# Deferred write-back of the FFN hidden operands, and staggered reloads of the residual rows at the start of the down projection

A Trainium2 kernel in Tile, reviewed for correctness before it was run.

## The reference

~~~python
import math
import jax, jax.numpy as jnp
from jax import lax
import numpy as np
D_MODEL = 1024
BATCH = 1
SEQ = 1024
DEPTH = 1
CHUNK = 64
HEAD_DIM = 64
N_HEADS_A = 8
N_HEADS_B = 8
WIDTH_A = N_HEADS_A * HEAD_DIM
WIDTH_B = N_HEADS_B * HEAD_DIM
LEFT_CHUNKS = 8
BAND = (LEFT_CHUNKS + 1) * CHUNK
REL_CLIP = 256
N_REL = 2 * REL_CLIP + 1
SB_BLOCK = 128
D_FF = -(-8 * D_MODEL // (3 * 256)) * 256
IN_COLS = 3 * WIDTH_A + 3 * WIDTH_B + 2 * D_MODEL
DEEPNORM_ALPHA = (2 * DEPTH) ** 0.25
DEEPNORM_BETA = (8 * DEPTH) ** -0.25
LN_EPS = 1e-5
kernel_name = "hybrid_chunk_relbias_stickbreaking_deepnorm"
def layer_norm(x, g, b):
    xf = x.astype(jnp.float32)
    mu = jnp.mean(xf, axis=-1, keepdims=True)
    var = jnp.mean(jnp.square(xf - mu), axis=-1, keepdims=True)
    y = (xf - mu) * lax.rsqrt(var + LN_EPS) * g.astype(jnp.float32) + b.astype(jnp.float32)
    return y.astype(x.dtype)
def chunk_band_attention(q, k, v, rel_bias):
    B, S, H, dh = q.shape
    nc = S // CHUNK
    qc = q.reshape(B, nc, CHUNK, H, dh)
    pad = ((0, 0), (LEFT_CHUNKS * CHUNK, 0), (0, 0), (0, 0))
    kp = jnp.pad(k, pad).reshape(B, nc + LEFT_CHUNKS, CHUNK, H, dh)
    vp = jnp.pad(v, pad).reshape(B, nc + LEFT_CHUNKS, CHUNK, H, dh)
    kb = jnp.concatenate([kp[:, j:j + nc] for j in range(LEFT_CHUNKS + 1)], axis=2)
    vb = jnp.concatenate([vp[:, j:j + nc] for j in range(LEFT_CHUNKS + 1)], axis=2)
    scores = jnp.einsum('bcqhd,bckhd->bhcqk', qc, kb).astype(jnp.float32) / math.sqrt(dh)
    i = jnp.arange(CHUNK)[:, None]
    p = jnp.arange(BAND)[None, :]
    dist = LEFT_CHUNKS * CHUNK + i - p
    idx = jnp.clip(dist, -REL_CLIP, REL_CLIP) + REL_CLIP
    bias = rel_bias.astype(jnp.float32)[:, idx]
    valid = (jnp.arange(nc)[:, None] + jnp.arange(BAND)[None, :] // CHUNK - LEFT_CHUNKS) >= 0
    scores = scores + bias[None, :, None, :, :]
    scores = jnp.where(valid[None, None, :, None, :], scores, -jnp.inf)
    probs = jax.nn.softmax(scores, axis=-1).astype(v.dtype)
    out = jnp.einsum('bhcqk,bckhd->bcqhd', probs, vb)
    return out.reshape(B, S, H * dh)
def stick_breaking_attention(q, k, v):
    B, S, H, dh = q.shape
    nb = S // SB_BLOCK
    scale = 1.0 / math.sqrt(dh)
    qb = q.reshape(B, nb, SB_BLOCK, H, dh).transpose(1, 0, 2, 3, 4)
    key_pos = jnp.arange(S)
    def one_block(args):
        q_blk, blk = args
        z = jnp.einsum('bqhd,bshd->bhqs', q_blk, k).astype(jnp.float32) * scale
        t = blk * SB_BLOCK + jnp.arange(SB_BLOCK)
        causal = (key_pos[None, :] < t[:, None])[None, None]
        log_keep = jnp.where(causal, jax.nn.log_sigmoid(-z), 0.0)
        suffix = lax.cumsum(log_keep, axis=3, reverse=True) - log_keep
        log_w = jnp.where(causal, jax.nn.log_sigmoid(z) + suffix, -jnp.inf)
        w = jnp.exp(log_w).astype(v.dtype)
        return jnp.einsum('bhqs,bshd->bqhd', w, v)
    out = lax.map(one_block, (qb, jnp.arange(nb)))
    return out.transpose(1, 0, 2, 3, 4).reshape(B, S, H * dh)
def setup_inputs(seed: int = 0) -> dict:
    key = jax.random.key(seed)
    ks = jax.random.split(key, 16)
    D = D_MODEL
    x = jax.random.normal(ks[0], (BATCH, SEQ, D), jnp.float32)
    w_in = jax.random.normal(ks[1], (DEPTH, D, IN_COLS), jnp.float32) * D ** -0.5
    col_scale = jnp.concatenate([
        jnp.ones((2 * WIDTH_A,)), jnp.full((WIDTH_A,), DEEPNORM_BETA),
        jnp.ones((2 * WIDTH_B,)), jnp.full((WIDTH_B,), DEEPNORM_BETA),
        jnp.ones((2 * D,))]).astype(jnp.float32)
    w_in = w_in * col_scale
    b_gate = 0.01 * jax.random.normal(ks[2], (DEPTH, 2 * D), jnp.float32)
    rel_bias = 0.1 * jax.random.normal(ks[3], (DEPTH, N_HEADS_A, N_REL), jnp.float32)
    w_proj_a = jax.random.normal(ks[4], (DEPTH, WIDTH_A, D), jnp.float32) * WIDTH_A ** -0.5
    w_proj_b = jax.random.normal(ks[5], (DEPTH, WIDTH_B, D), jnp.float32) * WIDTH_B ** -0.5
    w_out = jax.random.normal(ks[6], (DEPTH, D, D), jnp.float32) * (D ** -0.5 * DEEPNORM_BETA)
    ln1_g = 1.0 + 0.02 * jax.random.normal(ks[7], (DEPTH, D), jnp.float32)
    ln1_b = 0.02 * jax.random.normal(ks[8], (DEPTH, D), jnp.float32)
    w_ffn_in = jax.random.normal(ks[9], (DEPTH, D, 2 * D_FF), jnp.float32) * D ** -0.5
    w_ffn_out = jax.random.normal(ks[10], (DEPTH, D_FF, D), jnp.float32) * (D_FF ** -0.5 * DEEPNORM_BETA)
    ln2_g = 1.0 + 0.02 * jax.random.normal(ks[11], (DEPTH, D), jnp.float32)
    ln2_b = 0.02 * jax.random.normal(ks[12], (DEPTH, D), jnp.float32)
    return {"x": x, "w_in": w_in, "b_gate": b_gate, "rel_bias": rel_bias,
            "w_proj_a": w_proj_a, "w_proj_b": w_proj_b, "w_out": w_out,
            "ln1_g": ln1_g, "ln1_b": ln1_b, "w_ffn_in": w_ffn_in,
            "w_ffn_out": w_ffn_out, "ln2_g": ln2_g, "ln2_b": ln2_b}
def reference(x, w_in, b_gate, rel_bias, w_proj_a, w_proj_b, w_out,
              ln1_g, ln1_b, w_ffn_in, w_ffn_out, ln2_g, ln2_b):
    B, S, D = x.shape
    split_pts = np.cumsum([WIDTH_A, WIDTH_A, WIDTH_A, WIDTH_B, WIDTH_B, WIDTH_B, D]).tolist()
    for l in range(DEPTH):
        h = x @ w_in[l]
        qa, ka, va, qb, kb, vb, ga, gb = jnp.split(h, split_pts, axis=-1)
        heads_a = lambda t: t.reshape(B, S, N_HEADS_A, HEAD_DIM)
        heads_b = lambda t: t.reshape(B, S, N_HEADS_B, HEAD_DIM)
        y_a = chunk_band_attention(heads_a(qa), heads_a(ka), heads_a(va), rel_bias[l]) @ w_proj_a[l]
        y_b = stick_breaking_attention(heads_b(qb), heads_b(kb), heads_b(vb)) @ w_proj_b[l]
        gate_a = jax.nn.sigmoid(ga + b_gate[l, :D])
        gate_b = jax.nn.sigmoid(gb + b_gate[l, D:])
        mix = (gate_a * y_a + gate_b * y_b) @ w_out[l]
        x = layer_norm(DEEPNORM_ALPHA * x + mix, ln1_g[l], ln1_b[l])
        gu = x @ w_ffn_in[l]
        g, u = jnp.split(gu, 2, axis=-1)
        ffn = (jax.nn.silu(g) * u) @ w_ffn_out[l]
        x = layer_norm(DEEPNORM_ALPHA * x + ffn, ln2_g[l], ln2_b[l])
    return x
_drawn_inputs = setup_inputs
def setup_inputs(seed=0):
    import zlib
    import numpy as np
    out = dict(_drawn_inputs(seed))
    spreads = {}
    factors = {'b_gate': 64.0,
     'rel_bias': 8.0,
     'w_proj_a': 3.309,
     'ln1_g': 2.749,
     'ln1_b': 2.86,
     'ln2_g': 7.991,
     'ln2_b': 8.159}
    for name, (base, spread) in spreads.items():
        noise = np.random.default_rng([zlib.crc32(name.encode()), seed]).standard_normal(out[name].shape)
        drawn = base * np.exp(spread * noise) if base else spread * noise
        out[name] = __import__('jax').numpy.asarray(drawn.astype(out[name].dtype))
    for name, factor in factors.items():
        out[name] = (out[name] * factor).astype(out[name].dtype)
    return out
~~~

## The kernel before

This version passed the check below.

~~~python
from contextlib import ExitStack
import numpy as np
import concourse.bacc as _bacc
import concourse.bass as bass
import concourse.tile as tile
from concourse import bass_utils, mybir
from concourse.masks import make_identity
from concourse._compat import with_exitstack
F32 = mybir.dt.float32
F32R = mybir.dt.float32r
AF = mybir.ActivationFunctionType
ALU = mybir.AluOpType
PSUM = bass.MemoryType.PSUM
DRAM = bass.MemoryType.DRAM
P = 128
S = 1024
D = 1024
KT = D // P
DH = 64
N_PAIR = 4
N_REL = 513
D_FF = 2816
NF = D_FF // P
NP2 = NF // 2
ORDER = (5, 1, 3, 6, 2, 7, 4)
ALPHA = 2.0 ** 0.25
EPS = 1e-5
BIG = 1e30
HW = 512
LO, HI = slice(0, HW), slice(HW, 2 * HW)
LAG = 2
LEAD = (5, 6, 6, 7, 8, 8, 9, 10, 10, 11, 12, 13)
FILL = (30.0, 66.0)
SLOTS = dict(bw=9, pt=4, yt=3, qs=2, kh=2, kl=2, v=2, gt=3, kp=4, op=8, xt=16)
BANKS = dict(mm=2, sc=2, tr=3, pv=1)
@with_exitstack
def hybrid_trunk_kernel(ctx: ExitStack, tc, x, xt, w_in, b_gate, rel_bias, w_proj,
                        w_out, ln1_g, ln1_b, w_ffn_in, w_ffn_out, ln2_g, ln2_b, out):
    nc = tc.nc
    cst = ctx.enter_context(tc.tile_pool(name="cst", bufs=1))
    sml = ctx.enter_context(tc.tile_pool(name="sml", bufs=4))
    ps = ctx.enter_context(tc.tile_pool(name="ps", bufs=1, space=PSUM))
    dr = ctx.enter_context(tc.tile_pool(name="dr", bufs=1, space=DRAM))
    pool = ctx.enter_context(tc.tile_pool(name="slots", bufs=1))
    def slot(tag, name, dtype=F32):
        return pool.tile([P, 1024], dtype, tag=tag, name=name, bufs=SLOTS[tag])
    turn_of = {}
    def cycle(tags, name, dtype=F32):
        turn_of[tags] = turn_of.get(tags, -1) + 1
        return slot(tags[turn_of[tags] % len(tags)], name, dtype)
    QKV = ("qs", "kh", "kl", "v")
    def bank(tag, name):
        return ps.tile([P, HW], F32, tag=tag, name=name, bufs=BANKS[tag])
    def dram(name, n):
        return [dr.tile([P, 1024], F32, name=f"{name}{i}") for i in range(n)]
    mm = nc.tensor.matmul
    tr = nc.tensor.transpose
    dma = nc.sync.dma_start
    ident = cst.tile([P, P], F32, name="ident")
    make_identity(nc, ident)
    neghalf = cst.tile([P, 1], F32, name="neghalf")
    nc.gpsimd.memset(neghalf, -0.5)
    bg = cst.tile([P, 16], F32, name="bg")
    q_dr = [dr.tile([2 * P, S], F32, name=f"q_dr{i}") for i in range(8)]
    k_dr = [dr.tile([2 * P, S], F32, name=f"k_dr{i}") for i in range(8)]
    v_dr = dram("v_dr", 16)
    y_dr = dram("y_dr", 8)
    g_dr = dram("g_dr", 16)
    m_dr = dram("m_dr", 8)
    x1_dr = dram("x1_dr", 8)
    left_dr = {(p, i): dr.tile([P, 1024 if p == 4 else HW], F32, name=f"left_dr{p}_{i}")
               for i in range(NP2) for p in ORDER}
    rel_dr = dr.tile([8, 896], F32, name="rel_dr")
    def split(dst_h, dst_l, src):
        nc.scalar.copy(dst_h, src)
        nc.vector.tensor_tensor(dst_l, src, dst_h.bitcast(F32), ALU.subtract)
    def mm3(acc, pairs):
        n = len(pairs)
        i = 0
        for lh, ll, rh, rl in pairs:
            mm(acc, lh, rh, start=(i == 0), stop=False)
            mm(acc, lh, rl, start=False, stop=False)
            i += 1
            mm(acc, ll, rh, start=False, stop=(i == n))
    def prep_left(W, nm, src, tag="op"):
        L = W["L"] = slot("gt", f"wL{nm}")
        dma(L, src)
        W["hl"] = split_w(L, f"wl{nm}", tag)
    def split_w(raw, nm, tag):
        h = slot(tag, f"{nm}h", F32R)
        l = slot(tag, f"{nm}l", F32R)
        split(h, l, raw)
        return h, l
    def prep_right(W, nm, src, tag, tag_a=None):
        sub = ALU.subtract
        L = W["L"]
        R = W["R"] = slot("gt", f"wR{nm}")
        dma(R, src)
        ta = slot("kp", f"ta{nm}")
        tb = slot("kp", f"tb{nm}")
        nc.vector.tensor_tensor(ta[:, LO], R[:, LO], L[:, LO], sub)
        nc.vector.tensor_tensor(tb[:, LO], R[:, HI], ta[:, LO], sub)
        nc.vector.tensor_tensor(tb[:, HI], L[:, HI], tb[:, LO], sub)
        W["hb"] = split_w(tb, f"wb{nm}", tag)
        nc.vector.tensor_tensor(ta[:, HI], R[:, HI], R[:, LO], sub)
        W["ha"] = split_w(ta, f"wa{nm}", tag_a or tag)
    def prep_last(W, nm, tag):
        c = slot(tag, f"wc{nm}", F32R)
        split(c[:, LO], c[:, HI], W["R"][:, HI])
        W["c"] = c
    def product(acc, W, ops, p, first):
        if p == 3:
            wh, wl = W["c"][:, LO], W["c"][:, HI]
        else:
            key, half = {1: ("hl", LO), 2: ("hl", HI), 5: ("ha", LO), 7: ("ha", HI),
                         6: ("hb", LO), 4: ("hb", HI)}[p]
            wh, wl = W[key][0][:, half], W[key][1][:, half]
        for kt in range(4):
            ks = slice(kt * P, (kt + 1) * P)
            rh, rl = ops[p][kt]
            for i, (lw, rx) in enumerate(((wh, rh), (wh, rl), (wl, rh))):
                mm(acc, lw[:, ks], rx, start=(first and kt == i == 0),
                   stop=(kt == 3 and i == 2), skip_group_check=not first)
    def pair_steps(nm, W, ops, c, done, xtag="mm"):
        st = {}
        def begin(key, tag, p):
            st[key] = bank(tag, f"{key}{nm}")
            product(st[key], W, ops, p, True)
        def add(dst, src):
            nc.vector.tensor_tensor(dst, src, dst, ALU.add)
        def p1():
            begin("sx", xtag, 1)
            nc.scalar.copy(c("11"), st["sx"])
        def p2():
            begin("sy", "sc", 2)
            add(c("11"), st["sy"])
            done("11", None)
        def p6():
            product(st["sx"], W, ops, 6, False)
            nc.scalar.copy(c("12"), st["sx"])
        def p5():
            begin("sz", "sc", 5)
            nc.scalar.copy(c("22"), st["sz"])
        def p7():
            product(st["sx"], W, ops, 7, False)
            add(c("22"), st["sx"])
            done("22", None)
        def p3():
            product(st["sz"], W, ops, 3, False)
            add(c("12"), st["sz"])
            done("12", None)
        def p4():
            product(st["sx"], W, ops, 4, False)
            done("21", st["sx"])
        return [p1, p2, p6, p5, p7, p3, p4]
    work = []
    for br in range(2):
        for i in range(4):
            work.append(("qk", br * 4 + i, br * 12 + i, br * 12 + 4 + i))
            if i % 2:
                work.append(("v", br * 4 + i - 1, br * 12 + 8 + i - 1, br * 12 + 8 + i))
    N_GATE = 2
    work += [("g", j, 24 + j, 32 + j) for j in range(N_GATE)]
    Wa = [dict() for _ in work]
    def left(i):
        prep_left(Wa[i], f"p{i}", w_in[work[i][2]])
    def right(i):
        prep_right(Wa[i], f"p{i}", w_in[work[i][3]], "op")
        prep_last(Wa[i], f"p{i}", "kp")
    sops = {}
    s_tags = iter(["bw"] * 9 + ["pt"] * 4 + ["yt"] * 3)
    for kt in range(4):
        for nm in ("s24", "s13"):
            sops[nm, kt] = tuple(slot(next(s_tags), f"{nm}{p}{kt}", F32R) for p in "hl")
    order_k = [0, 4, 1, 5, 2, 6, 3, 7]
    xraw = [None] * KT
    for k in order_k:
        xraw[k] = cycle(QKV, f"xraw{k}")
    left(0)
    for k in order_k:
        dma(xraw[k][:, LO], xt[k * P:(k + 1) * P, LO])
    xh = [slot("xt", f"xh{k}", F32R) for k in range(KT)]
    xl = [slot("xt", f"xl{k}", F32R) for k in range(KT)]
    for k in order_k:
        split(xh[k][:, LO], xl[k][:, LO], xraw[k][:, LO])
    R0 = slot("gt", "wRp0")
    dma(R0, w_in[work[0][3]])
    Wa[0]["hr"] = split_w(R0, "wrp0", "op")
    for k in order_k[:2]:
        dma(xraw[k][:, HI], xt[k * P:(k + 1) * P, HI])
    left(1)
    for k in order_k[2:]:
        dma(xraw[k][:, HI], xt[k * P:(k + 1) * P, HI])
    for k in order_k:
        split(xh[k][:, HI], xl[k][:, HI], xraw[k][:, HI])
    for kt in range(4):
        a, b = xraw[kt], xraw[kt + 4]
        s13 = slot("kp", f"s13_{kt}")
        s24 = slot("kp", f"s24_{kt}")
        nc.vector.tensor_tensor(s13[:, LO], a[:, HI], b[:, HI], ALU.add)
        nc.vector.tensor_tensor(s24[:, LO], s13[:, LO], a[:, LO], ALU.subtract)
        nc.vector.tensor_tensor(s24[:, HI], b[:, LO], s24[:, LO], ALU.subtract)
        nc.vector.tensor_tensor(s13[:, HI], a[:, LO], a[:, HI], ALU.subtract)
        for src, nm in ((s24, "s24"), (s13, "s13")):
            split(*sops[nm, kt], src)
    def s_op(nm, half):
        return [tuple(t[:, half] for t in sops[nm, kt]) for kt in range(4)]
    ops_x = {1: [(xh[k][:, LO], xl[k][:, LO]) for k in range(4)],
             2: [(xh[k][:, LO], xl[k][:, LO]) for k in range(4, 8)],
             4: [(xh[k][:, HI], xl[k][:, HI]) for k in range(4, 8)],
             5: s_op("s13", LO), 7: s_op("s13", HI), 6: s_op("s24", LO), 3: s_op("s24", HI)}
    def small_inputs():
        rel_sb = cycle(QKV, "rel_sb")[0:8, 0:896]
        rel_in = cycle(QKV, "rel_in")[0:8, 0:N_REL]
        dma(rel_in, rel_bias)
        nc.vector.tensor_copy(rel_sb[:, 383:896], rel_in[:, ::-1])
        nc.vector.tensor_copy(rel_sb[:, 0:383], rel_in[:, 512:513].to_broadcast([8, 383]))
        dma(rel_dr, rel_sb)
        dma(bg, b_gate)
    def store_hl(d, hi, lo):
        for h in range(2):
            rows = slice(h * DH, (h + 1) * DH)
            dma(d[h * P:h * P + DH], hi[rows].bitcast(F32))
            dma(d[h * P + DH:(h + 1) * P], lo[rows])
    def project_plain(i):
        W, pair = Wa[i], work[i][1]
        accs = {}
        for half in (LO, HI):
            for side, key in enumerate(("hl", "hr")):
                tag = "pv" if side and half == HI else "tr"
                acc = accs[side, half.start] = bank(tag, f"plain{side}_{half.start}")
                wh, wl = W[key]
                mm3(acc, [(wh[:, k * P:(k + 1) * P], wl[:, k * P:(k + 1) * P],
                           xh[k][:, half], xl[k][:, half]) for k in (0, 4, 1, 5, 2, 6, 3, 7)])
        def take():
            for side, (scale, d) in enumerate(((-0.125, q_dr), (1.0, k_dr))):
                h = cycle(QKV, f"hi{side}_{i}", F32R)
                t = cycle(QKV, f"lo{side}_{i}")
                for half in (LO, HI):
                    acc = accs[side, half.start]
                    nc.scalar.activation(h[:, half], acc, AF.Copy, scale=scale)
                    nc.vector.scalar_tensor_tensor(t[:, half], acc, scale,
                                                   h[:, half].bitcast(F32),
                                                   ALU.mult, ALU.subtract)
                store_hl(d[pair], h, t)
        return take
    def project(i):
        kind, pair = work[i][:2]
        tl = {}
        def tile_of(side):
            if side not in tl:
                tl[side] = cycle(QKV, f"c{side}_{i}")
            return tl[side]
        def c(name):
            return tile_of(name[1])[:, (LO, HI)[int(name[0]) - 1]]
        def out_qk(side):
            scale = (-0.125 if pair < 4 else 0.125) if side == "1" else 1.0
            t = tl[side]
            h = cycle(QKV, f"hi{side}_{i}", F32R)
            nc.scalar.activation(h, t, AF.Copy, scale=scale)
            nc.vector.scalar_tensor_tensor(t, t, scale, h.bitcast(F32), ALU.mult, ALU.subtract)
            d = (q_dr, k_dr)[side == "2"]
            store_hl(d[pair], h, t)
        def out_v(side):
            pr = pair + int(side) - 1
            vs = [cycle(QKV, f"v{pr}_{h}", F32R).rearrange("p (t c) -> p t c", t=8)
                  for h in range(2)]
            for hf in range(2):
                tp = bank("tr", f"vtp{pr}_{hf}")
                for j in range(4):
                    o = hf * HW + j * P
                    tr(tp[:, j * P:(j + 1) * P], tl[side][:, o:o + P], ident)
                t3 = tp.rearrange("p (t c) -> p t c", t=4)
                ts_ = slice(4 * hf, 4 * hf + 4)
                for h in range(2):
                    split(vs[h][:, ts_, 0:DH], vs[h][:, ts_, DH:P],
                          t3[:, :, h * DH:(h + 1) * DH])
            for h in range(2):
                dma(v_dr[2 * pr + h].rearrange("p (t c) -> p t c", t=8), vs[h].bitcast(F32))
        def out_g(side):
            dma(g_dr[2 * pair + int(side) - 1], tl[side])
        out = dict(qk=out_qk, v=out_v, g=out_g)[kind]
        def done(name, acc):
            if name == "21":
                nc.scalar.copy(c("21"), acc)
                out("1")
            elif name == "12":
                out("2")
        return pair_steps(f"p{i}", Wa[i], ops_x, c, done)
    def run_pairs(steps, left, right, also=lambda i: None, first=2):
        n = len(steps)
        for j in range(first):
            steps[j][0]()
            steps[j][1]()
        for i in range(n):
            rest = steps[i][2:] if i < first else steps[i]
            for j, p in enumerate(rest):
                p()
                if j == 0 and i + 1 < n:
                    right(i + 1)
                if j == 1 and i + 2 < n:
                    left(i + 2)
            also(i)
    def load_w(srcs, name, raw, hl, lo_eng):
        r = raw(f"wr_{name}")
        hi = hl(f"wh_{name}", F32R)
        lo = hl(f"wl_{name}", F32R)
        srcs = srcs if isinstance(srcs, list) else [(slice(0, 1024), srcs)]
        for cs, src in srcs:
            dma(r[:, cs], src)
        nc.scalar.copy(hi, r)
        lo_eng.tensor_tensor(lo, r, hi.bitcast(F32), ALU.subtract)
        return hi, lo
    def of(tag):
        return lambda name, dtype=F32: slot(tag, name, dtype)
    def load_gate(i, lo_eng):
        return load_w(w_in[24 + (i % 2) * 8 + i // 2], f"g{i}", of("op"), of("op"), lo_eng)
    def gate(i, w):
        gt = slot("gt", f"gate{i}")
        for hf, cs in enumerate((LO, HI)):
            acc = bank("mm", f"gps{i}_{hf}")
            for k in range(KT):
                ks = slice(k * P, (k + 1) * P)
                for j, (lw, rx) in enumerate(((w[0], xh), (w[0], xl), (w[1], xh))):
                    mm(acc, lw[:, ks], rx[k][:, cs], start=(k == j == 0),
                       stop=(k == KT - 1 and j == 2))
                    yield 1.0
            nc.scalar.copy(gt[:, cs], acc)
        dma(g_dr[i], gt)
    left(2)
    take = project_plain(0)
    right(1)
    take()
    run_pairs([project(i) for i in range(1, len(work))], lambda i: left(i + 1) if i > 1 else None,
              lambda i: right(i + 1), lambda i: small_inputs() if i == 2 else None)
    first_gate = 2 * N_GATE
    first_w = load_gate(first_gate, nc.vector)
    def load_qk(hd):
        i, h = hd["i"], hd["h"]
        n = 2 * i + h
        q, k = (d[i][h * P:(h + 1) * P] for d in (q_dr, k_dr))
        for key, part in (("qs", None), ("kh", 0), ("kl", DH)):
            t = hd[key] = slot(key, f"{key}{n}", F32R)
            if part is None:
                dma(t.bitcast(F32), q)
            else:
                for half in (slice(0, DH), slice(DH, P)):
                    dma(t[half].bitcast(F32), k[part:part + DH])
        if hd["br"] == 0:
            hd["bias"] = rel_bias_tile(hd["n"])
    def load_v(hd):
        n = 2 * hd["i"] + hd["h"]
        t = slot("v", f"v{n}", F32R)
        dma(t.bitcast(F32), v_dr[n])
        hd["v"] = t.rearrange("p (t c) -> p t c", t=8)
    def scores(name, hd, b, c0, n):
        q = hd["qs"][:, b * P:(b + 1) * P]
        ksl = slice(b * P + c0, b * P + c0 + n)
        sc = bank("sc", name)
        mm(sc[:, 0:n], q, hd["kh"][:, ksl], start=True, stop=False)
        mm(sc[:, 0:n], q, hd["kl"][:, ksl], start=False, stop=True)
        return sc
    def weight_tiles(nm, g):
        if g == 0:
            return [slot("bw", f"w_{nm}_{i}") for i in range(4)]
        t = [slot("bw", f"w_{nm}_{i}") for i in range(2)]
        return [t[0][:, 0:512], t[0][:, 512:896], t[1][:, 0:256], t[1][:, 256:384]]
    def rel_bias_tile(head):
        braw = slot("kp", f"braw{head}")
        src = rel_dr[head:head + 1, 0:640]
        dma(braw[:, 0:640],
            bass.AP(tensor=src.tensor, offset=src.offset, ap=[[1, P], [1, 640]]))
        bias = slot("kp", f"bias{head}")
        nc.scalar.activation(bias[:, 0:640], braw[:, 0:640][:, ::-1], AF.Copy, scale=-1.0)
        nc.gpsimd.memset(bias[0:DH, 576:640], BIG)
        nc.gpsimd.memset(bias[DH:P, 0:DH], BIG)
        return bias
    def soft_block(hd, b, s):
        nm = f"a{hd['n']}_{b}"
        bias = hd["bias"]
        w = min(5, 8 - b) * P
        st = sml.tile([P, 4], F32, name=f"st_{nm}", tag="st", bufs=8)
        cuts = [(0, 320), (320, 320)] if w == 640 else [(0, w)]
        for i, (c0, n) in enumerate(cuts):
            sc = scores(f"sc_{nm}_{i}", hd, b, c0, n)
            nc.vector.tensor_tensor_reduce(
                out=s[:, c0:c0 + n], in0=sc[:, 0:n], in1=bias[:, c0:c0 + n],
                op0=ALU.add, op1=ALU.min, scale=1.0,
                scalar=(3.0e38 if i == 0 else st[:, 0:1]), accum_out=st[:, i:i + 1])
        m = len(cuts) - 1
        nc.scalar.activation(s[:, 0:w], s[:, 0:w], AF.Exp, bias=st[:, m:m + 1],
                             scale=-1.0, accum_out=st[:, 2:3])
        nc.vector.reciprocal(st[:, 3:4], st[:, 2:3])
        nc.gpsimd.tensor_scalar(s[:, 0:w], s[:, 0:w], st[:, 3:4], 0.0, ALU.mult, ALU.add)
    aside = []
    def ident_ps():
        if not aside:
            aside.append(bank("tr", "ident_ps"))
            nc.vector.memset(aside[0], 0.0)
            nc.vector.tensor_copy(aside[0][:, 0:P], ident)
        return aside[0]
    def stick_block(hd, b, be):
        nm = f"b{hd['n']}_{b}"
        w = (8 - b) * P
        kp = slot("kp", f"kp_{nm}")
        nc.gpsimd.memset(be[:, 0:1], 0.0)
        c1 = max((4 - b) * P, 320)
        cuts = [(0, c1), (c1, w - c1)] if b < 4 else [(0, w)]
        for c0, n in cuts:
            sc = scores(f"sc_{nm}_{c0}", hd, b, c0, n)
            e = c0 + n
            m0 = max(c0, 1)
            nc.scalar.activation(kp[:, c0:e], sc[:, 0:n], AF.Sigmoid, scale=-1.0)
            nc.scalar.activation(be[:, m0:e], sc[:, m0 - c0:n], AF.Sigmoid)
            if c0 == 0:
                nc.vector.tensor_tensor_scan(kp[:, 0:P], kp[:, 0:P], ident_ps()[:, 0:P], 0.0,
                                             ALU.mult, ALU.add)
            s0 = max(c0, P)
            if s0 < e:
                nc.vector.tensor_tensor_scan(kp[:, s0:e], kp[:, s0:e], ident_ps()[:, 0:e - s0],
                                             kp[:, s0 - 1:s0], ALU.mult, ALU.bypass)
            nc.gpsimd.tensor_tensor(be[:, m0:e], be[:, m0:e], kp[:, m0 - 1:e - 1], ALU.mult)
    def value_steps(hd, g, wt):
        br, h = hd["br"], hd["h"]
        reach = (4, 8)[br]
        q0 = 4 * g
        nm = f"{'ab'[br]}{hd['n']}_{g}"
        pv = []
        kbs = [4, 5, 6, 7, 3, 2, 1, 0] if g == 0 else [7, 6, 5, 4]
        steps = []
        for i, kb in enumerate(kbs):
            lo_q = max(q0, kb - reach)
            hi_q = min(q0 + 3, kb)
            n = (hi_q - lo_q + 1) * P
            pts = []
            def turn(kb=kb, lo_q=lo_q, hi_q=hi_q, n=n, pts=pts):
                tp = bank("tr", f"tp_{nm}_{kb}")
                for qb in range(lo_q, hi_q + 1):
                    tr(tp[:, (qb - lo_q) * P:(qb - lo_q + 1) * P],
                       wt[qb - q0][:, (kb - qb) * P:(kb - qb + 1) * P], ident)
                pt = slot("pt", f"pt_{nm}_{kb}", F32R)
                split(pt[:, 0:n], pt[:, HW:HW + n], tp[:, 0:n])
                pts.append(pt)
            def mult(i=i, kb=kb, lo_q=lo_q, n=n, pts=pts):
                v = hd["v"]
                if i == 0:
                    pv.append(bank("pv", f"pv_{nm}"))
                last = i == len(kbs) - 1
                cs = slice((lo_q - q0) * P, (lo_q - q0) * P + n)
                pt = pts[0]
                mm(pv[0][:, cs], v[:, kb, :], pt[:, 0:n], start=(i == 0), stop=False)
                mm(pv[0][:, cs], v[:, kb, :], pt[:, HW:HW + n], start=False, stop=last)
                if last:
                    yt = hd["yt"]()
                    r = slice(h * DH, (h + 1) * DH)
                    gs = slice(g * HW, (g + 1) * HW)
                    both, cs = (yt, gs) if h == 0 else (slot("yt", f"yv_{nm}"), LO)
                    nc.scalar.copy(both[:, cs], pv[0])
                    nc.vector.tensor_tensor(yt[r, gs], both[0:DH, cs], both[DH:P, cs], ALU.add)
                    if h == 1 and g == 1 and hd["i"] < 7:
                        dma(y_dr[hd["i"]], yt)
            steps.append((turn, mult, i == 0))
        return steps
    def fill_all():
        w = first_w
        for i in range(first_gate, 16):
            nxt = load_gate(i + 1, nc.gpsimd) if i < 15 else load_proj(0, 0, "op", nc.gpsimd)
            yield from gate(i, w)
            w = nxt
        for i in range(4):
            reload_y(i, nc.gpsimd)
        for cc in range(4):
            nxt = load_proj(0, cc + 1, "op", nc.gpsimd) if cc < 3 else None
            if cc < 3:
                reload_y(4 + cc, nc.gpsimd)
            for j in range(2):
                c = 2 * cc + j
                t = slot("gt", f"gA{c}")
                reload_gate(t, c, 0)
                for hf, cs in enumerate((LO, HI)):
                    acc = bank("mm", f"yAps{c}_{hf}")
                    for k in range(4):
                        ks = slice(j * HW + k * P, j * HW + (k + 1) * P)
                        for n, (lw, rx) in enumerate(((w[0], yh), (w[0], yl), (w[1], yh))):
                            mm(acc, lw[:, ks], rx[k][:, cs], start=(k == n == 0),
                               stop=(k == 3 and n == 2))
                            yield 1.0
                    nc.vector.tensor_tensor(t[:, cs], acc, t[:, cs], ALU.mult)
                if c < KEEP:
                    dma(m_dr[c], t)
                else:
                    kept[c] = t
            w = nxt
    def load_proj(br, cc, raw, eng):
        return load_w([(cs, w_proj[2 * cc + j][:, br * HW:(br + 1) * HW])
                       for j, cs in enumerate((LO, HI))], f"y{br}_{cc}", of(raw), of("op"), eng)
    KEEP, kept = 5, {}
    yh, yl = [None] * 8, [None] * 8
    def reload_y(i, eng):
        raw = slot("op", f"yraw{i}")
        dma(raw, y_dr[i])
        yh[i] = slot("xt", f"yh{i}", F32R)
        yl[i] = slot("xt", f"yl{i}", F32R)
        nc.scalar.copy(yh[i], raw)
        eng.tensor_tensor(yl[i], raw, yh[i].bitcast(F32), ALU.subtract)
    def reload_gate(t, c, br):
        dma(t, g_dr[2 * c + br])
        col = br * 8 + c
        nc.scalar.activation(t, t, AF.Sigmoid, bias=bg[:, col:col + 1])
    fill = fill_all()
    state = dict(t=0.0, done=False)
    def fill_until(t):
        while state["t"] < t and not state["done"]:
            try:
                state["t"] += next(fill)
            except StopIteration:
                state["done"] = True
    heads = []
    last_yt = []
    for i in range(8):
        ytile = []
        def yt_of(i=i, ytile=ytile):
            if not ytile:
                ytile.append(slot("yt", f"yt{i}"))
                last_yt[:] = ytile
            return ytile[0]
        for h in range(2):
            heads.append(dict(br=i // 4, h=h, n=(i % 4) * 2 + h, yt=yt_of, i=i))
    wunits, vsteps = [], []
    for hd in heads:
        for g in range(2):
            box = []
            for j in range(4):
                def unit(hd=hd, g=g, j=j, box=box):
                    if j == 0:
                        box.extend(weight_tiles(f"{'ab'[hd['br']]}{hd['n']}_{g}", g))
                    (soft_block, stick_block)[hd["br"]](hd, 4 * g + j, box[j])
                wunits.append(unit)
            for st in range(8 - 4 * g):
                vsteps.append((hd, g, st, box))
    wi = 0
    pend = []
    steps_of = {}
    nhead = 12
    goal = 0.0
    load_qk(heads[0])
    load_v(heads[0])
    for si, (hd, g, st, box) in enumerate(vsteps):
        hidx, pos = si // nhead, si % nhead
        if hidx < 15 and pos == 1:
            load_qk(heads[hidx + 1])
        if hidx < 15 and pos == 4:
            load_v(heads[hidx + 1])
        while wi < min(hidx * 8 + LEAD[pos], len(wunits)):
            wunits[wi]()
            wi += 1
        if st == 0:
            steps_of[(hidx, g)] = value_steps(hd, g, box)
        turn, mult, begins = steps_of[(hidx, g)][st]
        turn()
        last = goal
        goal += FILL[hd["br"]] / nhead
        fill_until(0.5 * (last + goal))
        pend.append((mult, begins))
        if len(pend) > LAG:
            m_, begins = pend.pop(0)
            if begins:
                fill_until(goal)
            m_()
        fill_until(goal)
    for m_, _ in pend:
        m_()
    yh[7], yl[7] = slot("xt", "yh7", F32R), slot("xt", "yl7", F32R)
    split(yh[7], yl[7], last_yt[0])
    fill_until(1e9)
    mh, ml = [], []
    for c in range(8):
        m_slot = of("bw") if c < 4 else lambda name, dtype: cycle(QKV, name, dtype)
        mh.append(m_slot(f"mh{c}", F32R))
        ml.append(m_slot(f"ml{c}", F32R))
    acc_t = [slot(tag, f"acc{tt}") for tt, tag in enumerate(["pt"] * 4 + ["yt"] * 3 + ["bw"])]
    for n, c in enumerate((6, 7, 5, 4, 0, 1, 2, 3)):
        if n % 2 == 0:
            w = load_proj(1, c // 2, "op", nc.vector)
        gB = slot("kp", f"gB{c}")
        reload_gate(gB, c, 1)
        if c in kept:
            mA = kept[c]
        else:
            mA = slot("op", f"mA{c}")
            dma(mA, m_dr[c])
        for hf, cs in enumerate((LO, HI)):
            acc = bank("sc", f"yBps{c}_{hf}")
            mm3(acc, [(w[0][:, ks], w[1][:, ks], yh[4 + k][:, cs], yl[4 + k][:, cs])
                      for k, ks in ((k, slice((c % 2) * HW + k * P, (c % 2) * HW + (k + 1) * P))
                                    for k in range(4))])
            nc.vector.tensor_tensor(gB[:, cs], acc, gB[:, cs], ALU.mult)
            nc.vector.tensor_tensor(mA[:, cs], gB[:, cs], mA[:, cs], ALU.add)
            split(mh[c][:, cs], ml[c][:, cs], mA[:, cs])
    def bcast(src, t):
        dma(t, bass.AP(tensor=src.tensor, offset=src.offset, ap=[[0, P], [1, D]]))
        return t
    def layer_norm(t, g, b, name, quick, done=lambda cs: None):
        st = sml.tile([P, 12], F32, name=f"bn_{name}", tag="bn")
        mv = sml.tile([P, 3], F32, name=f"mv_{name}", tag="mv")
        for hf in range(2):
            nc.vector.bn_stats(st[:, 6 * hf:6 * hf + 6], t[:, hf * HW:(hf + 1) * HW])
        nc.vector.bn_aggr(mv[:, 0:2], st)
        nc.vector.tensor_scalar(mv[:, 2:3], mv[:, 1:2], EPS, None, ALU.add)
        nc.gpsimd.tensor_tensor(mv[:, 2:3], mv[:, 2:3], neghalf, ALU.pow)
        nc.vector.scalar_tensor_tensor(t, t, mv[:, 0:1], g, ALU.subtract, ALU.mult)
        if quick:
            for cs in (LO, HI):
                nc.vector.scalar_tensor_tensor(t[:, cs], t[:, cs], mv[:, 2:3], b[:, cs],
                                               ALU.mult, ALU.add)
                done(cs)
        else:
            nc.scalar.activation(t, t, AF.Copy, scale=mv[:, 2:3])
            nc.gpsimd.tensor_tensor(t, t, b, ALU.add)
            done(slice(0, D))
    ops_1 = {p: [] for p in range(1, 8)}
    x1raw = []
    def x1_operands(hf, acc_t):
        for kt in range(4):
            tps = []
            for k in (kt, kt + 4):
                tp = bank("tr", f"x1ps{hf}_{k}")
                for j in range(4):
                    tr(tp[:, j * P:(j + 1) * P], acc_t[4 * hf + j][:, k * P:(k + 1) * P], ident)
                tps.append(tp)
            if hf == 0:
                raw = slot("op", f"x1raw{kt}")
                for i in range(2):
                    o = slot("xt", f"x1A1{i}_{kt}", F32R)
                    split(o[:, LO], o[:, HI], tps[i])
                    nc.scalar.copy(raw[:, (LO, HI)[i]], tps[i])
                    ops_1[1 + i].append((o[:, LO], o[:, HI]))
                x1raw.append(raw)
            else:
                raw = x1raw[kt]
                s13 = slot("kp", f"x1s13_{kt}")
                s24 = slot("kp", f"x1s24_{kt}")
                nc.scalar.copy(s13[:, LO], tps[1])
                nc.vector.tensor_tensor(s13[:, HI], raw[:, LO], tps[0], ALU.subtract)
                nc.vector.tensor_tensor(s13[:, LO], tps[0], s13[:, LO], ALU.add)
                o = slot("bw", f"x1A22_{kt}", F32R)
                split(o[:, LO], o[:, HI], tps[1])
                ops_1[4].append((o[:, LO], o[:, HI]))
                nc.vector.tensor_tensor(s24[:, LO], s13[:, LO], raw[:, LO], ALU.subtract)
                nc.vector.tensor_tensor(s24[:, HI], raw[:, HI], s24[:, LO], ALU.subtract)
                for src, pa, pb, tags in ((s24, 6, 3, ("xt",)), (s13, 5, 7, QKV)):
                    h = cycle(tags, f"x1S{pa}{pb}h_{kt}", F32R)
                    l = cycle(tags, f"x1S{pa}{pb}l_{kt}", F32R)
                    split(h, l, src)
                    ops_1[pa].append((h[:, LO], l[:, LO]))
                    ops_1[pb].append((h[:, HI], l[:, HI]))
    for tt in range(8):
        dma(acc_t[tt], x[tt * P:(tt + 1) * P, :])
    g1 = bcast(ln1_g, slot("kp", "ln1g"))
    b1 = bcast(ln1_b, slot("kp", "ln1b"))
    Wf = [dict() for _ in range(NF)]
    def left_f(f):
        prep_left(Wf[f], f"f{f}", w_ffn_in[f], "pt" if f == 2 else "op")
    def right_f(f):
        prep_right(Wf[f], f"f{f}", w_ffn_in[NF + f], ("bw", "pt")[f % 2],
                   "op" if f == 1 else None)
        if f:
            prep_last(Wf[f], f"f{f}", "op")
    h_of = {}
    def left_sums(i, t):
        ha, hb = h_of.pop(2 * i), h_of.pop(2 * i + 1)
        sa, sb = slot("op", f"sa{i}"), slot("op", f"sb{i}")
        tt = nc.gpsimd.tensor_tensor
        hi = t[:, LO].bitcast(F32R)
        nc.scalar.copy(hi, hb[:, HI])
        tt(sa[:, LO], ha[:, HI], hb[:, HI], ALU.add)
        tt(sb[:, LO], ha[:, LO], ha[:, HI], ALU.subtract)
        tt(sa[:, HI], sa[:, LO], ha[:, LO], ALU.subtract)
        tt(sb[:, HI], hb[:, LO], sa[:, HI], ALU.subtract)
        tt(hb[:, HI].bitcast(F32R), hb[:, HI], t[:, LO], ALU.subtract)
        for p, src in ((1, ha[:, LO]), (2, hb[:, LO]), (5, sa[:, LO]), (6, sa[:, HI]),
                       (7, sb[:, LO]), (3, sb[:, HI])):
            dma(left_dr[p, i], src)
        for cs, src in ((LO, t[:, LO]), (HI, hb[:, HI])):
            dma(left_dr[4, i][:, cs], src)
    def up_steps(f):
        tl = {}
        def c(name):
            if name == "12":
                if "h" not in tl:
                    tl["h"] = slot("bw" if f % 2 == 0 and f > 2 else "yt", f"h{f}")
                    h_of[f] = tl["h"]
                return tl["h"][:, LO]
            if "t" not in tl:
                tl["t"] = slot("bw" if f == 2 else "yt", f"gt{f}")
            return tl["t"][:, LO if name == "11" else HI]
        def done(name, acc):
            if name == "11":
                nc.scalar.activation(c("11"), c("11"), AF.Silu)
            elif name == "12":
                nc.vector.tensor_tensor(c("12"), c("12"), c("11"), ALU.mult)
            elif name == "21":
                h = tl["h"]
                nc.scalar.activation(h[:, HI], acc, AF.Silu)
                nc.vector.tensor_tensor(h[:, HI], h[:, HI], c("22"), ALU.mult)
                if f % 2:
                    left_sums(f // 2, tl["t"])
        return pair_steps(f"f{f}", Wf[f], ops_1, c, done, "pv" if f == 2 else "mm")
    for half_k in range(2):
        wo = [load_w(w_out[(4 * half_k + j) * P:(4 * half_k + j + 1) * P, :], f"o{half_k}_{j}",
                     of("gt"), of("xt"), nc.vector) for j in range(4)]
        if half_k == 1:
            left_f(0)
            right_f(0)
            left_f(1)
        for tt in range(8):
            ts_ = slice(tt * P, (tt + 1) * P)
            for hf, cs in enumerate((LO, HI)):
                acc = bank("mm" if hf == 0 else "sc", f"ops{half_k}_{tt}_{hf}")
                mm3(acc, [(mh[4 * half_k + j][:, ts_], ml[4 * half_k + j][:, ts_],
                           wo[j][0][:, cs], wo[j][1][:, cs]) for j in range(4)])
                nc.vector.scalar_tensor_tensor(
                    acc_t[tt][:, cs], acc_t[tt][:, cs], ALPHA if half_k == 0 else 1.0, acc,
                    ALU.mult, ALU.add)
            if half_k == 1:
                layer_norm(acc_t[tt], g1, b1, f"1_{tt}", tt % 4 >= 2)
                dma(x1_dr[tt], acc_t[tt])
                if tt % 4 == 3:
                    x1_operands(tt // 4, acc_t)
                if tt == 3:
                    left_f(2)
    prep_last(Wf[0], "f0", "op")
    run_pairs([up_steps(f) for f in range(NF)], lambda f: left_f(f) if f > 2 else None, right_f,
              first=3)
    acc_t = [slot("op", f"x1_{tt}") for tt in range(8)]
    rows = [[None] * NP2, [None] * NP2]
    row_tags = iter([("xt",)] * 16 + [("bw",)] * 6)
    steps = [(p, i) for p in ORDER for i in range(NP2)]
    base = {p: n * NP2 for n, p in enumerate(ORDER)}
    raw_l, t1, ops = {}, {}, {}
    def load_rows(side, i):
        rows[side][i] = cycle(next(row_tags), f"rows{side}_{i}")
        dma(rows[side][i], w_ffn_out[(2 * i + side) * P:(2 * i + side + 1) * P, :])
    def load(s):
        p, i = steps[s]
        if p in (5, 3):
            load_rows((5, 3).index(p), i)
        if i % 2 == 0:
            raw_l["t"] = slot("gt", f"raw{p}_{i}")
        raw_l[p, i] = raw_l["t"][:, (LO, HI)[i % 2]]
        dma(raw_l[p, i], left_dr[p, i])
    def right_sums(s):
        p, i = steps[s]
        tt = nc.vector.tensor_tensor
        a, b = rows[0][i], rows[1][i]
        if p == 5:
            t1[i] = slot("kp", f"t1_{i}")[:, LO]
            tt(t1[i], a[:, HI], a[:, LO], ALU.subtract)
        elif p == 3:
            tt(a[:, HI], b[:, HI], a[:, HI], ALU.subtract)
            tt(a[:, LO], a[:, HI], a[:, LO], ALU.add)
    def last_sum(i):
        a, b = rows[0][i], rows[1][i]
        nc.vector.tensor_tensor(b[:, LO], b[:, LO], a[:, LO], ALU.subtract)
    wide = iter(["pt"] * 4 + ["bw"] * 3 + ["kp"] * 4)
    def split_to(tags, name, src):
        t = cycle(tags, name, F32R)
        split(t[:, LO], t[:, HI], src)
        return t
    def split_left(s):
        p, i = steps[s]
        ops["l", s] = split_to(QKV, f"dl{p}_{i}", raw_l.pop((p, i)))
    def load_last(i):
        t = ops["l", base[4] + i] = slot(next(wide), f"dl4_{i}", F32R)
        dma(t.bitcast(F32), left_dr[4, i])
    def split_right(s):
        p, i = steps[s]
        if p == 5:
            src = t1.pop(i)
        else:
            src = rows[p in (3, 2, 4)][i][:, HI if p in (3, 7) else LO]
        ops["r", s] = split_to(("xt",) if p == 4 else QKV, f"dr{p}_{i}", src)
    def triple(acc, s, mt, last):
        l, r = ops["l", s], ops["r", s]
        fresh = steps[s][0] in (5, 1, 2)
        lh, ll = (l[:, o + mt * P:o + (mt + 1) * P] for o in (0, HW))
        for n, (lw, rx) in enumerate(((lh, r[:, LO]), (lh, r[:, HI]), (ll, r[:, LO]))):
            mm(acc, lw, rx, start=(fresh and steps[s][1] == n == 0), stop=(last and n == 2),
               skip_group_check=not fresh)
    def take(tt, half, bank_, first):
        dst = acc_t[tt][:, half]
        if first:
            nc.vector.scalar_tensor_tensor(dst, dst, ALPHA, bank_, ALU.mult, ALU.add)
        else:
            nc.vector.tensor_tensor(dst, bank_, dst, ALU.add)
    takes = {5: (4, HI, True), 1: (0, LO, True), 3: (0, HI, True), 6: (0, HI, False),
             2: (0, LO, False), 7: (4, HI, False)}
    def end_row(tt):
        layer_norm(acc_t[tt], *norm2, f"2_{tt}", True,
                   lambda cs: dma(out[tt * P:(tt + 1) * P, cs], acc_t[tt][:, cs]))
    LOADS, SPLITS = 9, 3
    queue = {"load": 0, "sums": 0, "l": 0, "r": 0}
    def advance(kind, upto, f):
        while queue[kind] <= min(upto, len(steps) - 1):
            f(queue[kind])
            queue[kind] += 1
    def feed(s):
        for d in range(SPLITS + 1):
            advance("load", min(s + LOADS, base[4] - 1), load)
            advance("sums", s + d + 1, right_sums)
            advance("l", min(s + d, base[4] - 1), split_left)
            advance("r", min(s + d, base[4] - 1), split_right)
    def set_of(k):
        return [bank(t, f"dn{k}_{mt}") for mt, t in enumerate(
            ("tr", "tr", "tr", "pv") if k % 2 else ("mm", "mm", "sc", "sc"))]
    sets = {}
    left = []
    for s, (p, i) in enumerate(steps[:base[4]]):
        feed(s)
        if p == 5 and i == 4:
            for tt in (4, 5, 6, 7, 0, 1, 2, 3):
                dma(acc_t[tt], x1_dr[tt])
        if i == 0 and p in (5, 1, 2):
            sets[p] = set_of({5: 1, 1: 2, 2: 3}[p])
            if p != 2:
                sets[{5: 3, 1: 6}[p]] = sets[p]
            if p == 1:
                sets[7] = sets[4] = sets[1]
        if left and i >= 1:
            take(*left.pop(0))
        if p == 6:
            load_last(i)
        if p == 2:
            last_sum(i)
        if p == 7:
            split_right(base[4] + i)
            if i == 0:
                norm2 = [bcast(src, slot("yt", f"ln2{n}"))
                         for src, n in ((ln2_g, "g"), (ln2_b, "b"))]
            if i in (6, 9):
                end_row((6, 9).index(i))
        for mt in range(4):
            triple(sets[p][mt], s, mt, i == NP2 - 1)
        if i == NP2 - 1:
            t0, half, first = takes[p]
            left = [(t0 + mt, half, sets[p][mt], first) for mt in range(4)]
    while left:
        take(*left.pop(0))
    for mt in range(4):
        for i in range(NP2):
            triple(sets[4][mt], base[4] + i, mt, i == NP2 - 1)
        if mt < 2:
            end_row(2 + mt)
        take(4 + mt, LO, sets[4][mt], True)
        end_row(4 + mt)
def granules(w):
    k, n = w.shape[0] // P, w.shape[1] // P
    return np.ascontiguousarray(w.reshape(k, P, n, P).transpose(2, 1, 0, 3).reshape(n, P, k * P))
def layout(inputs):
    arr = {n: np.asarray(a)[0] for n, a in inputs.items()}
    x = arr["x"][::-1]
    arrs = dict(
        x=x, xt=x.T, w_in=granules(arr["w_in"]), b_gate=arr["b_gate"].reshape(16, P).T,
        rel_bias=arr["rel_bias"],
        w_proj=granules(np.concatenate([arr["w_proj_a"], arr["w_proj_b"]])),
        w_out=arr["w_out"], ln1_g=arr["ln1_g"], ln1_b=arr["ln1_b"],
        w_ffn_in=granules(arr["w_ffn_in"]), w_ffn_out=arr["w_ffn_out"],
        ln2_g=arr["ln2_g"], ln2_b=arr["ln2_b"])
    return {n: np.ascontiguousarray(a) for n, a in arrs.items()}
def kernel(**inputs):
    arrs = layout(inputs)
    nc = _bacc.Bacc("TRN2", target_bir_lowering=False, num_devices=1,
                     dynamic_dma_scratch_size=1024)
    ap = {n: nc.dram_tensor(f"in_{n}_dram", a.shape, mybir.dt.from_np(a.dtype),
                            kind="ExternalInput").ap() for n, a in arrs.items()}
    o = nc.dram_tensor("out_0_dram", (1, S, D), F32, kind="ExternalOutput").ap()
    with tile.TileContext(nc) as tc:
        hybrid_trunk_kernel(tc, **ap, out=o[0])
    r = bass_utils.run_bass_kernel_spmd(
        nc, [{f"in_{n}_dram": a for n, a in arrs.items()}], core_ids=[0])
    return np.ascontiguousarray(r.results[0]["out_0_dram"][:, ::-1, :])
~~~

## The change

The FFN up phase produces, for each pair of hidden tiles, seven left operands that go to DRAM and are read back in the down projection. This version collects those stores in a list and issues them one step later, after each even tile, so that weight loads come first in the DMA queue. The last pair's stores are issued inside the first product of the down projection, with the operand needed first stored first. The prefetch depth of the first three steps is trimmed to match, and the eight residual tiles are loaded one per step instead of all at once.

~~~diff
--- before.py
+++ after.py
@@ -677,13 +677,17 @@
         tt(sb[:, LO], ha[:, LO], ha[:, HI], ALU.subtract)
         tt(sa[:, HI], sa[:, LO], ha[:, LO], ALU.subtract)
         tt(sb[:, HI], hb[:, LO], sa[:, HI], ALU.subtract)
         tt(hb[:, HI].bitcast(F32R), hb[:, HI], t[:, LO], ALU.subtract)
-        for p, src in ((1, ha[:, LO]), (2, hb[:, LO]), (5, sa[:, LO]), (6, sa[:, HI]),
+        for p, src in ((5, sa[:, LO]), (1, ha[:, LO]), (2, hb[:, LO]), (6, sa[:, HI]),
                        (7, sb[:, LO]), (3, sb[:, HI])):
-            dma(left_dr[p, i], src)
+            stores.append((left_dr[p, i], src))
         for cs, src in ((LO, t[:, LO]), (HI, hb[:, HI])):
-            dma(left_dr[4, i][:, cs], src)
+            stores.append((left_dr[4, i][:, cs], src))
+    stores = []
+    def store_left(n=99):
+        for _ in range(min(n, len(stores))):
+            dma(*stores.pop(0))
     def up_steps(f):
         tl = {}
         def c(name):
             if name == "12":
@@ -730,10 +734,10 @@
                 if tt == 3:
                     left_f(2)
     prep_last(Wf[0], "f0", "op")
     run_pairs([up_steps(f) for f in range(NF)], lambda f: left_f(f) if f > 2 else None, right_f,
-              first=3)
-    acc_t = [slot("op", f"x1_{tt}") for tt in range(8)]
+              lambda f: store_left() if f % 2 == 0 else None, first=3)
+    acc_t = [None] * 8
     rows = [[None] * NP2, [None] * NP2]
     row_tags = iter([("xt",)] * 16 + [("bw",)] * 6)
     steps = [(p, i) for p in ORDER for i in range(NP2)]
     base = {p: n * NP2 for n, p in enumerate(ORDER)}
@@ -805,9 +809,9 @@
             f(queue[kind])
             queue[kind] += 1
     def feed(s):
         for d in range(SPLITS + 1):
-            advance("load", min(s + LOADS, base[4] - 1), load)
+            advance("load", min(s + (LOADS if s > 2 else 9 - s), base[4] - 1), load)
             advance("sums", s + d + 1, right_sums)
             advance("l", min(s + d, base[4] - 1), split_left)
             advance("r", min(s + d, base[4] - 1), split_right)
     def set_of(k):
@@ -815,12 +819,15 @@
             ("tr", "tr", "tr", "pv") if k % 2 else ("mm", "mm", "sc", "sc"))]
     sets = {}
     left = []
     for s, (p, i) in enumerate(steps[:base[4]]):
+        if s in (3, 6):
+            store_left({3: 1, 6: 99}[s])
         feed(s)
-        if p == 5 and i == 4:
-            for tt in (4, 5, 6, 7, 0, 1, 2, 3):
-                dma(acc_t[tt], x1_dr[tt])
+        if p == 5 and i >= 3:
+            tt = (i + 1) % 8
+            acc_t[tt] = slot("op", f"x1_{tt}")
+            dma(acc_t[tt], x1_dr[tt])
         if i == 0 and p in (5, 1, 2):
             sets[p] = set_of({5: 1, 1: 2, 2: 3}[p])
             if p != 2:
                 sets[{5: 3, 1: 6}[p]] = sets[p]
~~~

## The check

The check is the build for the chip, then a run in the instruction-level simulator with its race detector on. The run must end, and the outputs must be finite and agree with the reference within bounds. The ways it can end:

A. it passes
B. a data race: two accesses to the same memory (SBUF, PSUM or DRAM) that nothing orders, a PSUM bank conflict among them
C. a semaphore race: a wait that different increments can meet, or an increment or clear that is not ordered with a wait and can change what the wait sees
D. deadlock or hang: instructions wait on each other for ever, whether the build finds the cycle, the simulator stops, or the run times out
E. NaN or inf turns up in an output or on the way
F. wrong values: finite, but they differ from the reference by more than the check allows
G. a read of memory that was never written or still holds another tile's data, or an access out of bounds
H. the build refuses the kernel: no space, an operand or instruction that the hardware rules do not allow, or a check of the builder such as low-precision accumulation
I. the chip stops the program with an error

## The review, before the run

**Store before load in DRAM.**
- `left_sums(i)` runs at f = 2i+1, and `store_left() if f % 2 == 0` flushes it after f = 2i+2. Pairs 0..9 are therefore out by f = 20.
- Pair 10 (f = 21) leaves eight entries in the list.
- Steps 0..10 are (5, i). For s = 0, 1, 2 the bound `s + (LOADS if s > 2 else 9 - s)` is always 9, so only `left_dr[5, 0..9]` is read.
- At s = 3, `store_left(1)` precedes `feed(s)` and pops `(5, sa[:, LO])`, which the reordered tuple puts first. `feed(3)` then loads steps 10 to 12: (5,10), (1,0), (1,1).
- The other seven entries leave at s = 6. The first one read is (1,10), step 21, loaded at s = 12. `load_last(10)` comes much later.
- Every read is traced after its write, so the tracked DRAM dependency supplies the completion wait.

**Trimmed prefetch.** At s = 2, `right_sums` reaches step 6 and `split_left` step 5, against loads up to 9. At s = 6, `right_sums(10)` needs `rows[0][10]`, which was loaded at s = 3. Safe.

**Source data at the delayed read.** After `left_sums` nothing writes `ha`, `hb`, `sa`, `sb` or `t`. `p4` is the last step of each f, and the next f takes fresh tiles. The p-to-source mapping is unchanged.

**Slots held longer.** This place deserves the least trust.
- `op` (8): at f = 4 before the flush, the live tiles are wc4, wl5 (2), wc5, wl6 (2), sa1, sb1. That is exactly 8.
- `yt` (3): h0, h1 and gt1 now wait for stores traced after f = 2, while `p6` of f = 2 first writes h2 in `yt`. Likewise h2, h3 and gt3 are held when `p1` of f = 4 first writes gt4.
- `bw` (9): four x1A22 tiles, four for wb6/wa6, and h4 make 9 when h6 is first written.

In traced order, these first writes need slots freed only by later-traced stores. This is a deadlock only if a store depends on the blocked write, and none does. Each store reads finished data and writes a DRAM tile not written before.

The blocked writes are on ScalarE and the stores are on the sync queue. The DMAs traced ahead of the stores, such as wR7 and wL8 at f = 6, fit the three `gt` slots beside wL7. Release follows a tile's accessors and other ready work may move ahead, so the stores run and free the slots.

The passing version already depends on this. `feed(0)` traces first writes of raw5_0, 2, 4, 6 and 8, five tiles in three `gt` slots, before any split that frees one. The order of first writes within each SBUF tag is also the same as before.

**Residual tiles.** `tt = (i + 1) % 8` for i = 3..10 gives 4,5,6,7,0,1,2,3, the old order and all eight. At s = 5 `op` holds three of them plus sa10 and sb10; the flush at s = 6 frees those two before the total could pass 8. The first `take` is at s = 12, after every `acc_t` entry is filled.

**End-of-phase holds.** h20 (`bw`), h21 and gt21 (`yt`) are held until the s = 6 stores. The next `bw` use is a row load for p = 3 with i ≥ 5, and the next `yt` use is `norm2` at p = 7. No conflict.

**Python scope.** `stores` and `store_left` are bound before any call. The new lambda lands on `also`, with `first=3` by keyword. `take` and `end_row` see the rebound `acc_t`. Reusing `tt` in the main loop disturbs no closure.

**PSUM, semaphores, numerics.** No bank, accumulation flag, dtype or arithmetic operation changes. The Trainium skill's page "DMA: Bandwidth & Descriptors" says queue order alone does not order a DMA read after an earlier DMA write; here the generated waits do that.

Chances: A 90%, B 1.5%, C 0.5%, D 5%, E 0.5%, F 1%, G 1%, H 0.4%, I 0.1%.

Forecast: A.

## The result

The version passed the check. It also gave the right result on a Trainium2 chip.

## An earlier try

An earlier version of this change produced NaN or inf:

~~~text
NonfiniteError: left_dr5_9_212 has 65536 nan elements, 100%
~~~

From that version to this one:

~~~diff
--- before.py
+++ after.py
@@ -687,10 +687,6 @@
     def store_left(n=99):
         for _ in range(min(n, len(stores))):
             dma(*stores.pop(0))
-    def ahead_f(f):
-        if 2 < f < NF:
-            left_f(f)
-        store_left()
     def up_steps(f):
         tl = {}
         def c(name):
@@ -738,7 +734,8 @@
                 if tt == 3:
                     left_f(2)
     prep_last(Wf[0], "f0", "op")
-    run_pairs([up_steps(f) for f in range(NF)], ahead_f, right_f, first=3)
+    run_pairs([up_steps(f) for f in range(NF)], lambda f: left_f(f) if f > 2 else None, right_f,
+              lambda f: store_left() if f % 2 == 0 else None, first=3)
     acc_t = [None] * 8
     rows = [[None] * NP2, [None] * NP2]
     row_tags = iter([("xt",)] * 16 + [("bw",)] * 6)
~~~

## Which parts matter

Each of these was run through the same check:

- the change without its part at lines 734 to 735 (from `first=3)`) of the kernel before: deadlocked ("DeadlockException: Deadlock detected! / Tile rows0_0_10968 (needed by I-10969, InstDMACopy from kernel.py::747) is waiting for a slot of tag 'xt' of pool 'slots' (bufs=16); all of that tag's slots are held by x1A10_0_7839, x1A10_1_7858, x1A10_2_7877, x1A10_3_7896, x1A11_0_7843, x1A11_1_7862, x1A11_2_7881, x1A11_3_7900, x1S63h_0_8086, x1S63h_1_8114, x1S63h_2_8142, x1S63h_3_8170, x1S63l_0_8087, x1S63l_1_8115, x1S63l_2_8143, x1S63l_3_8171. / Tile wbf5h_8709 (needed by I-8711, InstTensorCopy from kernel.py::75) is waiting for a slot of tag 'pt' of pool 'slot")
- the change without its part at lines 809 to 809 (from `advance("load", min(s + LOADS, base[4] - 1), load)`) of the kernel before: produced NaN or inf ("NonfiniteError: left_dr5_10_219 has 65536 nan elements, 100%")

## Why

**Stores before loads.** `left_sums` only queues the copies, so each `left_dr` tile must be stored in code order before its load.
- Pair i is queued in the last step of f = 2i+1. `lambda f: store_left() if f % 2 == 0 else None` issues it after f = 2i+2.
- `also(i)` runs on every trip, so pair 9, queued at f = 19, goes out at f = 20. Only pair 10's eight copies remain.
- In the earlier try the flush sat in the `left` callback, under `if j == 1 and i + 2 < n`. With n = 22 its last call is in trip i = 19, before `p4` of f = 19 queues pair 9.
- `feed(0)` then loaded steps 0 to 9, and `left_dr5_9_212` was entirely NaN.

**Prefetch limit.** Pair 10 must wait for `store_left({3: 1, 6: 99}[s])`.
- `LOADS if s > 2 else 9 - s` keeps the bound at 9 for s = 0, 1, 2.
- Without it, s = 1 reaches step 10, two trips before the store at s = 3. That run gave NaN in `left_dr5_10_219`.
- The tuple must begin with p = 5, because the store at s = 3 takes one entry. With p = 1 first, `feed(3)` would load `left_dr[5, 10]` ahead of its store (not run).

Once the store precedes the load in code, the dependency Tile tracks makes the load wait. A load traced first has no earlier store to wait for.

**Slots held by waiting stores.** The tag `yt` has three slots. After f = 1 they hold h0, h1 and gt1, all sources of pair 0's stores. In code order come the first write of h2 (`p6`, f = 2), the loads of wR3 and wL4, and then the stores. h2 waits for stores later in code.

This resolves because the stores read finished data and need nothing behind h2. They run on the sync engine and free the slots. At f = 6 the first write of h6 waits in the same way: `bw` is full with four x1A22 tiles, four of wb6/wa6, and h4. wR7 and wL8 precede pair 2's stores.

**The flush left out.** Without the lines that carry the flush, no store is issued until s = 3 and s = 6. In code order:
1. The operands x1A1… and x1S63… are written, then read by the up steps.
2. h2 is first written in f = 2, then wbf5h during trip i = 4.
3. The load of rows0_0 comes at s = 0.
4. The stores come last.

The tool names rows0_0 as waiting for `xt`, held by those operands, and wbf5h as waiting for `pt`. One cycle that fits:
- h3, first written in f = 3, needs the slot of h0, since h2 and gt3 hold the other two of `yt`.
- h0 is also the source of the store to `left_dr[1, 0]`, which must wait for the load of that tile traced ahead of it.
- That load, into a raw tile that follows the up phase's weight tiles in `gt`, waits for up steps that cannot pass f = 3.

Leaving that part out also restores the up-front `acc_t` list. A slot is given at first write, and neither printed waiter is an `acc_t` tile, so the missing flush is the likely cause.

**Residual tiles.** `tt = (i + 1) % 8` for i = 3..10 names all eight tiles in the old order. The first `take` is at s = 12. With sa10 and sb10 freed at s = 6, `op` stays within eight.

**Not settled.** The deadlock message is cut off. It does not print h3 or the holders of `pt`, so this cycle is inferred. In that run the loads of `left_dr[5, 0..10]` and `left_dr[1, 0..3]` are also traced ahead of their own stores, into raw tiles that follow the up phase's weight tiles in `gt`. Those stores, one of them out of h0, must wait for the loads, which may close a cycle without the sync order. Not run: other positions for the s = 6 flush, the old tuple order, and the up-front `acc_t` list with the flush kept.

## On a chip

This version was run on a Trainium2 chip and gave the right result, so the value question is closed for that run; its speed is not shown. In general, a pass leaves the DRAM round trip through `left_dr` resting on completion waits. The Trainium skill's page "DMA: Bandwidth & Descriptors" says that a DMA reading what an earlier DMA wrote is not ordered by sharing its queue or engine.

## The review in hindsight

The forecast was right. Two counts decided it: pairs 0..9 are out by f = 20, and the bound at s = 0, 1, 2 "is always 9". Those are the two places where the earlier try and the second part-out run produced NaN. The review also named held slots as the place to trust least, and a run with the flush left out did deadlock.

There is a real flaw in how it closed that doubt: "This is a deadlock only if a store depends on the blocked write, and none does." Its support, finished sources and DRAM tiles not written before, leaves out earlier loads of the tiles to be stored. The deadlocked run has such loads.

The supporting precedent fits only in part. It shows a first write waiting for a release traced later on another engine. But the five `raw` tiles in three `gt` slots are freed by splits on ScalarE and VectorE, not by stores on the sync engine.

The sound step was the one that other ready work may move ahead, so the stores run and free the slots.

## What to carry to other kernels

When stores are put in a list and issued later, count the trips on which the flush is really called, the last ones above all. A callback guarded by `i + 2 < n` stops before the end of the loop, and a load traced ahead of its store reads unwritten memory. Limit the consumer's prefetch to what has been issued by that trip. Delayed stores also hold their source slots, so list every earlier access to the memory they write, and check that none waits for work those slots are blocking.
